# A change to a kernel

A Trainium2 kernel in raw Bass. Each change is traced through the code before it is run; then its result is given, and at the end why.

## The inputs

From the reference program:

~~~python
D_MODEL = 2048
BATCH = 1
SEQ = 512
DEPTH = 1
N_MEM = 256
MEM_HEADS = 4
MEM_HEAD_DIM = 128
MEM_WIDTH = MEM_HEADS * MEM_HEAD_DIM
MLA_HEADS = 8
QK_NOPE = 128
QK_ROPE = 64
V_HEAD = 128
Q_LORA = 512
KV_LORA = 512
ROPE_THETA = 10000.0
MAX_POS_OFFSET = 4096
Q_BLOCK = 128
MLA_WIDTH = MLA_HEADS * V_HEAD
LRU_WIDTH = 1024
LRU_BLOCKS = 8
LRU_BLOCK_DIM = LRU_WIDTH // LRU_BLOCKS
CONV_WIDTH = 4
CONV_PAD_LEFT = 2
LRU_C = 8.0
MIX_WIDTH = MLA_WIDTH + LRU_WIDTH
SPLIT_CQ = Q_LORA
SPLIT_CKV = SPLIT_CQ + KV_LORA
SPLIT_KPE = SPLIT_CKV + QK_ROPE
SPLIT_LRUX = SPLIT_KPE + LRU_WIDTH
IN_WIDTH = SPLIT_LRUX + LRU_WIDTH
PEER_HEADS = 8
N_KEYS = 128
N_EXPERTS = N_KEYS * N_KEYS
PEER_QUERY = 256
PEER_HALF = PEER_QUERY // 2
PEER_TOPK = 16
TOKEN_BLOCK = 128
DN_ALPHA = (2.0 * DEPTH) ** 0.25
DN_BETA = (8.0 * DEPTH) ** -0.25
LN_EPS = 1e-5
RMS_EPS = 1e-6
kernel_name = "hybrid_mla_rglru_peer_encoder"
~~~

The reference program's inputs, by name, type and shape:

~~~text
x: float32 [1, 512, 2048]
mem: float32 [1, 256, 2048]
positions: int32 [1, 512]
in_ln_g: float32 [2048]
in_ln_b: float32 [2048]
w_in: float32 [1, 2048, 3136]
q_norm_g: float32 [1, 512]
w_uq: float32 [1, 512, 1536]
kv_norm_g: float32 [1, 512]
w_ukv: float32 [1, 512, 2048]
conv_w: float32 [1, 4, 1024]
conv_b: float32 [1, 1024]
lru_wa: float32 [1, 2, 8, 128, 128]
lru_ba: float32 [1, 2, 1024]
lru_wx: float32 [1, 2, 8, 128, 128]
lru_bx: float32 [1, 2, 1024]
lru_lambda: float32 [1, 2, 1024]
attn_out_g: float32 [1, 1024]
lru_out_g: float32 [1, 1024]
w_out: float32 [1, 2048, 2048]
ln1_g: float32 [1, 2048]
ln1_b: float32 [1, 2048]
w_mq: float32 [1, 2048, 512]
w_mk: float32 [1, 2048, 512]
w_mv: float32 [1, 2048, 512]
w_mo: float32 [1, 512, 2048]
ln2_g: float32 [1, 2048]
ln2_b: float32 [1, 2048]
w_pq: float32 [1, 2048, 2048]
sub_keys1: float32 [1, 128, 128]
sub_keys2: float32 [1, 128, 128]
peer_u: float32 [1, 16384, 2048]
peer_v: float32 [1, 16384, 2048]
ln3_g: float32 [1, 2048]
ln3_b: float32 [1, 2048]
~~~

## The kernel

This version passes the check below. Parts that the changes do not touch are left out, as marked.

~~~python
import math
from contextlib import ExitStack
import numpy as np
import concourse.bass as bass
from concourse import mybir
F32 = mybir.dt.float32
I32 = mybir.dt.int32
U32 = mybir.dt.uint32
ALU = mybir.AluOpType
ACT = mybir.ActivationFunctionType
AX = mybir.AxisListType.X
P = 128
D = 2048
# ... lines 14 to 22 left out
LW = 1024
NL = LW // P
PH = 8
NK = 128
TOPK = 16
HK = PH * TOPK
HALVES = 2 * PH
CQ, CKV, KPE, LRUX = 512, 1024, 1088, 2112
ALPHA = 2.0 ** 0.25
LN_EPS = 1e-5
RMS_EPS = 1e-6
ATT_SCALE = (NOPE + ROPE) ** -0.5
MEM_SCALE = 128.0 ** -0.5
TW = 1024
NW = 8
BANK = 512
ARENA = 53184
C_CONVW, C_CONVB, C_BA, C_BX, C_LAM, C_QG, C_KVG, C_AG, C_LG, C_FREQ, C_SIGN = 0, 32, 40, 56, 72, 88, 92, 96, 104, 112, 113
NCOL = 114
TWO_PI_A = 6.28125
TWO_PI_B = float(np.float32(round((2 * math.pi - TWO_PI_A) * 2 ** 20) / 2 ** 20))
TWO_PI_C = float(2 * math.pi - TWO_PI_A - TWO_PI_B)
ROUND = 12582912.0
PAIRS = HEADS // 2
OUT_BANK = 2
def score_bank(m):
    return 3 + m % 3
def turn_bank(m):
    return 6 + m % 2
def query_bank(hp, k):
    return (3 * hp + k) % 2
QUAD = [0, 1, 2, 3]
KEY_BANKS = [6, 4, 6, 6]
VALUE_BANK = [6, 0]
DB = 2
DT = DB * P
ET = 4
CH = 2 * TOPK
HC = 2
TG = 32
PW = 2 * TW
SLOTS = 4
TILES = [40, 32, 32, 24]
FIRST = [sum(TILES[:g]) for g in range(4)]
GCAP = max(TILES)
PQ_AFTER = [2, 5, 8, 11]
# ... lines 69 to 75 stand in the diff
    n = k - HALVES_BEFORE
    return 1 + n if n < 4 else 5 + (n - 4) * (POSITIONS - 8) // (2 * RSTEPS - HALVES_BEFORE - 4)
ROUTE_POS = {8: 2, 15: 3}
W_UNITS = ([f"mix0.{h}.{c}" for h in range(2) for c in QUAD] + ["mix2.0a", "b0.q", "mix2.0", "mix2.1a"]
           + [f"b0.wo{c}" for c in QUAD] + ["mix2.1", "b0.pq0", "b0.pq1", "mix231.2", "mix231.3", "mix31.0", "mix31.1", "b0.pq2", "d.q", "b0.pq3a", "b0.pq3"] + [f"d.wo{c}" for c in QUAD]
           + ["b1.q", "d.pq0", "d.pq1a"] + [f"b1.wo{c}" for c in QUAD] + ["d.pq1", "d.pq2", "d.pq3"])
PART_UNITS = {"mix2.0a": 3, "mix2.0": 1, "mix2.1a": 1, "mix2.1": 3,
              "b0.pq3a": 1, "b0.pq3": 3, "d.pq1a": 1, "d.pq1": 3}
for _t in range(TILES[0]):
    W_UNITS.append(f"U0.{_t}")
    if _t in PQ_AFTER:
        W_UNITS.append(f"b1.pq{PQ_AFTER.index(_t)}")
for _g in range(4):
    W_UNITS += [f"V{_g}.{c}.{l}" for c in QUAD for l in range(TILES[_g] // ET)]
    if _g < 3:
        W_UNITS += [f"U{_g + 1}.{t}" for t in range(TILES[_g + 1])]
def weigh_pos(q):
    if q < TILES[0] // 8:
        return (0, 1, 2, 3, 5)[q]
    g = max(k for k in range(4) if FIRST[k] // 8 <= q)
    i = q - FIRST[g] // 8
    start = sum(TILES[:g]) + sum(TILES[1:g])
    return start + 12 + 8 * i if 8 * i + 8 < TILES[g] else start + TILES[g]
GATES_AFTER = {q: 2 * sum(1 for k in range(2 * RSTEPS) if half_pos(k) < weigh_pos(q - 2)) + 5 for q in range(5, NK // 8)}
def pairs_of(unit):
    if unit in PART_UNITS:
        return PART_UNITS[unit]
    if unit[:4] == "mix0":
        return 2
    return 1 if unit[0] in "UV" or ".wo" in unit else 4
W_AT, _n = {}, 0
for _u in W_UNITS:
    _n += pairs_of(_u)
    W_AT[_u] = _n
PE_STEPS = ([f"b0.x1T{q}" for q in QUAD] + ["b0.qT", "b0.sc", "b0.pT", "b0.pv"] + [f"b0.x2T{q}" for q in QUAD]
            + ["b0.pqT0", "b0.key0", "b0.pqT1", "b0.key1"] + [f"d.x1T{g}" for g in range(4)] + ["b0.pqT2"]
            + [f"d.x1T{g}" for g in range(4, 8)] + ["b0.key2", "d.sc0", "d.sc1", "d.pT0", "b0.pqT3", "d.pT1", "b0.key3",
                                                    "d.pv"]
            + [f"b1.x1T{q}" for q in QUAD] + [f"d.x2T{g}" for g in range(4)] + ["b1.qT", "b1.sc"]
            + [f"d.x2T{g}" for g in range(4, 8)]
            + ["b1.pT", "d.key0.0", "d.key0.1", "b1.pv", "d.key1.0", "d.key1.1", "d.key2.0", "d.key2.1"]
            + [f"b1.x2T{q}" for q in QUAD] + ["d.key3.0", "d.key3.1"]
            + [f"b1.{n}{c}" for c in QUAD for n in ("pqT", "key")])
PE_AT = {n: k + 1 for k, n in enumerate(PE_STEPS)}
ACT_STEPS = ([f"b0.x1T{q}" for q in QUAD] + ["b0.q", "b0.qT", "b0.exp", "b0.pT", "b0.pv"]
             + [f"b0.x2T{q}" for q in QUAD] + ["b0.pq0", "b0.pqT0", "b0.key0", "b0.pq1", "b0.pqT1", "b0.key1", "b0.pq2"]
             + [f"d.x1T{g}" for g in range(4)] + ["b0.pqT2"] + [f"d.x1T{g}" for g in range(4, 8)]
             + ["b0.key2", "d.q", "d.exp0", "d.exp1", "b0.pq3", "d.pT0", "b0.pqT3", "d.pT1", "b0.key3", "d.pv"]
             + [f"b1.x1T{q}" for q in QUAD] + ["b1.q"] + [f"d.x2T{g}" for g in range(4)] + ["b1.qT"]
             + [f"d.x2T{g}" for g in range(4, 8)] + ["b1.exp", "d.pq0", "b1.pT", "d.key0.0", "d.key0.1", "b1.pv"]
             + ["d.pq1", "d.key1.0", "d.key1.1", "d.pq2", "d.key2.0", "d.key2.1"] + [f"b1.x2T{q}" for q in QUAD]
             + ["d.pq3", "d.key3.0", "d.key3.1"] + [f"b1.{n}{c}" for c in QUAD for n in ("pq", "pqT", "key")])
ACT_AT = {n: k + 1 for k, n in enumerate(ACT_STEPS)}
DVE_STEPS = ([f"mix0.{c}" for c in QUAD] + ["ln1_0", "b0.max", "b0.prob", "mix2.0"]
             + [f"b0.wo{c}" for c in QUAD] + ["b0.x2", "mix2.1"]
             + [f"mix{b}.{c}" for c in (2, 3) for b in (2, 3, 1)] + ["ln1_2"]
             + [f"mix{b}.{c}" for c in (0, 1) for b in (3, 1)] + ["ln1_3", "ln1_1", "d.max0", "d.max1", "d.prob0", "d.prob1"]
# ... lines 133 to 139 stand in the diff
MORE_U, MORE_V = (26, 2 * HALVES_BEFORE - 22), (22, 2 * HALVES_BEFORE - 26)
def buffer_turns(times):
    last, turns = {}, []
    for r in range(4 * RSTEPS):
        open_now = [e for e in range(len(times)) if any(a <= r < b for a, b in times[e])]
        e = min(open_now, key=lambda k: last.get(k, -1))
        turns.append((e, last.get(e)))
        last[e] = r
    return turns
ALWAYS = (0, 4 * RSTEPS)
U_TURNS = buffer_turns([[ALWAYS], [ALWAYS], [MORE_U, (U2_FROM, 4 * RSTEPS)], [EARLY]])
V_TURNS = buffer_turns([[ALWAYS], [ALWAYS], [(V2_FROM, 4 * RSTEPS)], [MORE_V], [EARLY]])
U2_LATE = min(r for r in range(U2_FROM, 4 * RSTEPS) if U_TURNS[r][0] == 2)
U_MORE_LAST = max(r for r in range(U2_FROM) if U_TURNS[r][0] == 2)
V_MORE_LAST = max(r for r in range(V2_FROM) if V_TURNS[r][0] == 3)
def fills(turns, r):
    return sum(1 for k in range(r + 1) if turns[k][0] == turns[r][0])
def chunk_of(j):
    return j // 8 if j < RSTEPS // 2 else 12 + (j - RSTEPS // 2) // 8
class InOrder:
    def __init__(self, eng, sem):
        self.eng, self.sem, self.base, self.k, self.outer = eng, sem, 0, 0, []
    def __call__(self, ins, tick=None):
        ins.then_inc(self.sem, 1)
        self.k += 1
        self.eng.wait_ge(self.sem, self.base + self.k)
        if tick is not None:
            self.eng.sem_inc(tick, 1)
    def enter(self, i, per):
        self.outer.append((self.base + self.k, per))
        self.base, self.k = self.base + self.k + i * per, 0
    def leave(self, count):
        start, per = self.outer.pop()
        assert self.k == per, (self.k, per)
        self.base, self.k = start + count * per, 0
def build(nc, x, memT, pos, cols_d, w_once, w_mix, w_row, w_feat, wq_pairs, lru_w, keysT, gains, peer_u, peer_v,
          peer_ut, peer_vt, gates_d, out):
    N_ONCE = w_once.shape[0]
    with ExitStack() as ctx:
        def sem(name):
            return ctx.enter_context(nc.semaphore(name))
        base = nc.sbuf_base
        arena = ctx.enter_context(nc.sbuf_tensor("arena", [P, ARENA], F32))
        at0 = [0]
        def place(name, cols, at=None, dt=F32):
            at = at0[0] if at is None else at
# ... lines 186 to 235 left out
        G = place("g", GCAP * DT, 32768)
# ... lines 237 to 240 left out
        assert at0[0] == SC2 and 32768 + GCAP * DT <= SC2
# ... lines 242 to 244 left out
        WS = place("gate staging", NK * TG, SC2)
        WD = [SCR1, place("gates of tiles", 2048, SC2 + D)]
# ... lines 247 to 254 left out
        CA = place("first part", CH, dt=U32)
# ... lines 256 to 261 left out
        S1D, S2D = place("first keys", DB * HK), place("second keys", DB * HK)
# ... lines 263 to 272 left out
        TB = arena[:, at0[0]:at0[0] + 3 * DT]
        assert at0[0] + 3 * DT <= ARENA
# ... lines 275 to 290 left out
            return ps[:, k:k + 2, :].rearrange("p a n -> p (a n)")
        def col(k):
            return COLS[:, k:k + 1]
        def feature(kt):
            return Y4[:, :, bass.ds(kt, 1), :].rearrange("p b a t -> p b (a t)")
        def by_block(v):
            return v.rearrange("p (b t) -> p b t", b=NB)
        def xrow(b):
            return X[:, b * D:(b + 1) * D]
        consts_set = sem("consts_set")
        consts2_set = sem("consts2_set")
        cols_in = sem("cols_in")
        keys_in = sem("keys_in")
        x_in = [sem(f"x_in{b}") for b in range(NB)]
        mem_in = [sem(f"mem_in{e}") for e in range(2)]
        pos_in = sem("pos_in")
        gain0_in, gain1_in, gain2_in, gain3_in = (sem(f"gain{k}_in") for k in range(4))
        w_full = [sem(f"w_full{s}") for s in range(NW)]
        w_used = sem("w_used")
        mem_ev = sem("mem_ev")
        ln0_done = sem("ln0_done")
        x0T_mm, x0T_ev = sem("x0T_mm"), sem("x0T_ev")
        lw_full = [sem(f"lw_full{e}") for e in range(2)]
        r_mm = sem("r_mm")
        xbank_free, gbank_free, rbank_free = sem("xbank_free"), sem("gbank_free"), sem("rbank_free")
        conv_done, lru_done, u_ready = sem("conv_done"), sem("lru_done"), sem("u_ready")
        tanh_done, lam_abs, lam_exp = sem("tanh_done"), sem("lam_abs"), sem("lam_exp")
        angle, rope_tab = sem("angle"), sem("rope_tab")
        l2_ev = sem("l2_ev")
        rms_sq, rms_added, rms_sum = sem("rms_sq"), sem("rms_added"), sem("rms_sum")
        rms_mm, rms_done = sem("rms_mm"), sem("rms_done")
        kr_done = sem("kr_done")
        kv_ev = sem("kv_ev")
        wq_full = sem("wq_full")
        qpe_mm, qn_mm, qn_ev, qr_done = sem("qpe_mm"), sem("qn_mm"), sem("qn_ev"), sem("qr_done")
        qz_set, qpe_read = sem("qz_set"), sem("qpe_read")
        s_mm, nmx_done, exp_done, p_done = sem("s_mm"), sem("nmx_done"), sem("exp_done"), sem("p_done")
        t_mm, pt_ev, pv_mm, o_ev = sem("t_mm"), sem("pt_ev"), sem("pv_mm"), sem("o_ev")
        wb_full = [sem(f"wb_full{s}") for s in range(SLOTS)]
        wb_used = sem("wb_used")
        steps_mm, steps_ev, steps_dv = sem("steps_mm"), sem("steps_ev"), sem("steps_dv")
        u_full = [sem(f"u_full{e}") for e in range(4)]
        v_full = [sem(f"v_full{e}") for e in range(5)]
        u_free, v_free = sem("u_free"), sem("v_free")
        gel_done, act_done = sem("gel_done"), sem("act_done")
        sk_free, idx_ready, top_done, gate_exp, gated = (sem(n) for n in ("sk_free", "idx_ready", "top_done", "gate_exp", "gated"))
# ... lines 337 to 342 stand in the diff
        y_ready, y_out = sem("y_ready"), sem("y_out")
        dve_done, dve_tick, act_tick = sem("dve_done"), sem("dve_tick"), sem("act_tick")
        block = ctx.enter_context(nc.Block())
        @block.sync
        def _(sp):
            half = KT * MEM // 2
            sp.dma_start(MEMT[:, 0:half], memT[:, 0:half]).then_inc(mem_in[0], 16)
            sp.dma_start(W[:, 0:TW], w_once[0]).then_inc(w_full[0], 16)
            sp.dma_start(MEMT[:, half:2 * half], memT[:, half:2 * half]).then_inc(mem_in[1], 16)
            sp.dma_start(COLS, cols_d).then_inc(cols_in, 16)
            for s in range(1, NW):
                sp.dma_start(W[:, s * TW:(s + 1) * TW], w_once[s]).then_inc(w_full[s], 16)
            def load_x(b):
                sp.dma_start(X[:, b * D:(b + 1) * D], x[b * P:(b + 1) * P, :]).then_inc(x_in[b], 16)
            load_x(0)
            sp.dma_start(GAIN_G, gains[0:1, :].partition_broadcast(P)).then_inc(gain0_in, 16)
            sp.dma_start(GAIN_B, gains[1:2, :].partition_broadcast(P)).then_inc(gain0_in, 16)
            for s in range(NW):
                sp.wait_ge(w_used, s + 1)
                sp.dma_start(W[:, s * TW:(s + 1) * TW], w_once[NW + s]).then_inc(w_full[s], 16)
                if s < 3:
                    load_x(s + 1)
            sp.dma_start(KEYS, keysT).then_inc(keys_in, 16)
            sp.dma_start(TMP.bitcast(I32), pos.partition_broadcast(P)).then_inc(pos_in, 16)
            with sp.Fori(2, N_ONCE // NW) as i:
                for s in range(NW):
                    sp.wait_ge(w_used, i * NW + (s - NW + 1))
                    sp.dma_start(W[:, s * TW:(s + 1) * TW],
                                 w_once[bass.ds(i * NW + s, 1), :, :].rearrange("t p n -> p (t n)")
                                 ).then_inc(w_full[s], 16)
            done = N_ONCE // NW * NW
            for t in range(done, N_ONCE):
                sp.wait_ge(w_used, t - NW + 1)
                sp.dma_start(W[:, (t - done) * TW:(t - done + 1) * TW], w_once[t]).then_inc(w_full[t - done], 16)
            at = [0]
            def pair(src, unit):
                n = at[0]
                s = (n + 1) % SLOTS
                if n < SLOTS:
                    sp.wait_ge(w_used, N_ONCE - 2 * SLOTS + 2 + 2 * n)
                else:
                    sp.wait_ge(wb_used, n - SLOTS + 1)
                sp.dma_start(W2[s], src).then_inc(wb_full[s], 16)
                at[0] += 1
                assert at[0] <= W_AT[unit] and at[0] > W_AT[unit] - pairs_of(unit), (unit, at)
            def pairs(src, first, count, unit):
                for k in range(first, first + count):
                    pair(src[k], unit)
            MQ, MO, PQ = 0, 4, 8
            for h in range(2):
                for c in QUAD:
                    pairs(w_mix, 4 * c + 2 * h, 2, f"mix0.{h}.{c}")
            pairs(w_mix, 0, 3, "mix2.0a")
            pairs(w_row, MQ, 4, "b0.q")
            pairs(w_mix, 3, 1, "mix2.0")
            pairs(w_mix, 4, 1, "mix2.1a")
            for c in QUAD:
                pairs(w_row, MO + c, 1, f"b0.wo{c}")
            pairs(w_mix, 5, 3, "mix2.1")
            pairs(w_row, PQ, 4, "b0.pq0")
            pairs(w_row, PQ + 4, 4, "b0.pq1")
            for c in (2, 3):
                pairs(w_mix, 4 * c, 4, f"mix231.{c}")
            for c in (0, 1):
                pairs(w_mix, 4 * c, 4, f"mix31.{c}")
            pairs(w_row, PQ + 8, 4, "b0.pq2")
            pairs(w_feat, 0, 4, "d.q")
            pairs(w_row, PQ + 12, 1, "b0.pq3a")
            pairs(w_row, PQ + 13, 3, "b0.pq3")
            for c in QUAD:
                pairs(w_row, MO + c, 1, f"d.wo{c}")
            pairs(w_row, MQ, 4, "b1.q")
            pairs(w_feat, 4, 4, "d.pq0")
            pairs(w_feat, 8, 1, "d.pq1a")
            for c in QUAD:
                pairs(w_row, MO + c, 1, f"b1.wo{c}")
            pairs(w_feat, 9, 3, "d.pq1")
# ... lines 420 to 447 stand in the diff
                        sp.wait_ge(wb_used, W_AT[f"V2.3.{TILES[2] // ET - 1}"])
                        sp.dma_start(GAIN3_G, gains[6:7, :].partition_broadcast(P)).then_inc(gain3_in, 16)
                        sp.dma_start(GAIN3_B, gains[7:8, :].partition_broadcast(P)).then_inc(gain3_in, 16)
                    start += 2 * TILES[g]
            p = 0
            for g in range(4):
                for t in range(TILES[g]):
                    pair(peer_ut[FIRST[g] + t], f"U{g}.{t}")
                    if g == 0 and t in PQ_AFTER:
                        c = PQ_AFTER.index(t)
                        pairs(w_row, PQ + 4 * c, 4, f"b1.pq{c}")
                    beside(p)
                    p += 1
                for c in QUAD:
                    for l in range(TILES[g] // ET):
                        pair(peer_vt[(FIRST[g] // ET + l) * 4 + c], f"V{g}.{c}.{l}")
                        beside(p)
                        p += 1
            sp.wait_ge(y_ready, 1)
            sp.dma_start(out[0:P, :], ACC).then_inc(y_out, 16)
            sp.wait_ge(y_ready, 2)
            sp.dma_start(out[P:2 * P, :], ACC1).then_inc(y_out, 16)
            for b in (2, 3):
                for half in range(2):
                    sp.wait_ge(y_ready, 2 * b + half - 1)
                    cols = slice(half * D // 2, (half + 1) * D // 2)
                    sp.dma_start(out[b * P:(b + 1) * P, cols], xrow(b)[:, cols]).then_inc(y_out, 16)
            sp.wait_ge(y_out, 16 * 6)
        @block.gpsimd
        def _(pool):
            pool.memset(IDENT, 0.0).then_inc(consts_set, 1)
            pool.memset(ONES, 1.0).then_inc(consts_set, 1)
            for e in range(2):
                pool.memset(LX[e], 0.0).then_inc(consts_set, 1)
            pool.iota(IOTA, pattern=[[1, NK]], base=0, channel_multiplier=0,
                      allow_small_or_imprecise_dtypes=True).then_inc(consts_set, 1)
            pool.wait_ge(consts_set, 5)
            pool.affine_select(out=IDENT, in_=IDENT, compare_op=ALU.not_equal, fill=1.0, base=0,
                               pattern=[[-1, P]], channel_multiplier=1).then_inc(consts2_set, 1)
            for n in range(NL):
                if n >= 2:
                    pool.wait_ge(r_mm, n - 1)
                pool.dma_start(LWT[n % 2], lru_w[n]).then_inc(lw_full[n % 2], 16)
            pool.wait_ge(lru_done, NL + 1)
            pool.dma_start(WQ, wq_pairs[0]).then_inc(wq_full, 16)
            for e in range(2):
# ... lines 494 to 503 left out
            def load_gates(q):
                pool.wait_ge(g_ready, q - 1)
                pool.dma_start(WD[q % 2].rearrange("p (g n) -> p g n", g=DT // TG),
                               gates_d[:, :, q * 8 * TG:(q + 1) * 8 * TG].rearrange("g p n -> p g n")
                               ).then_inc(wd_in_late[q % 2], 16)
            def u_row(r):
# ... lines 510 to 512 left out
                if r == U2_LATE:
                    pool.wait_ge(gates_out, 16 * (DT // TG))
# ... lines 515 to 538 left out
            for j in range(RSTEPS):
                for s in range(4):
# ... lines 541 to 548 left out
                    for q in range(5, NK // 8):
                        if GATES_AFTER[q] == 4 * j + s:
                            load_gates(q)
        @block.tensor
        def _(pe):
# ... lines 554 to 746 left out
            def mix(blocks, banks, first, count, unit):
                for j in range(first, first + count):
# ... lines 749 to 752 left out
            def mix2(c, first, count, part=""):
                told(f"mix0.{c}")
                mix([2], [c], first, count, f"mix2.{c}{part}")
# ... lines 756 to 759 left out
            def from_xt(k, unit, first=0, count=4):
                for j in range(first, first + count):
# ... lines 762 to 824 left out
            def d_features(k, unit, first=0, count=4):
                for f in range(first, first + count):
                    w = wpair()
                    for kt in range(KT):
                        last = pe.matmul(ps[:, k + f // 2, (f % 2) * DT:(f % 2 + 1) * DT], w[:, kt * P:(kt + 1) * P],
                                         XTD[:, kt * DT:(kt + 1) * DT], start=(kt == 0), stop=(kt == KT - 1))
                    used(last, unit)
            def d_scores():
                evicted("d.q")
                for tb in range(DB):
                    for h in range(MH):
                        last = pe.matmul(ps[:, 2 * tb + h // 2, (h % 2) * MEM:(h % 2 + 1) * MEM],
                                         QTD[:, h * DT + tb * P:h * DT + (tb + 1) * P], KM[:, h * MEM:(h + 1) * MEM],
# ... lines 838 to 845 left out
            def d_memory():
                evicted("d.pT1")
                for h in range(MH):
                    for m in range(2):
                        last = pe.matmul(ps[:, 4 + h // 2, (h % 2) * DT:(h % 2 + 1) * DT],
                                         VM[:, m * 512 + h * P:m * 512 + (h + 1) * P],
                                         DPRT[:, (2 * h + m) * DT:(2 * h + m + 1) * DT], start=(m == 0), stop=(m == 1))
                did(last, "d.pv")
                evicted("d.pv")
                for c in QUAD:
                    w = wpair()
                    for tb in range(DB):
                        if c >= 2:
                            told(f"d.wo{c - 2}.{tb}")
                        for kt in range(4):
                            last = pe.matmul(bank((c % 2) * 2 + tb), OTD[:, kt * DT + tb * P:kt * DT + (tb + 1) * P],
# ... lines 862 to 867 left out
            def d_keys(c):
                evicted(f"d.pq{c}")
                for tb in range(DB):
                    for f in range(4):
                        last = pe.matmul(ps[:, KEY_BANKS[c] + tb, f * P:(f + 1) * P],
                                         QF[c % 2][:, f * DT + tb * P:f * DT + (tb + 1) * P],
# ... lines 874 to 959 left out
            def u_tile(g, t, between=None):
# ... lines 961 to 964 left out
                for kt in range(KT):
                    if kt == KT // 2 and between is not None:
                        one_hots(between, 2)
                    last = pe.matmul(ps[:, (e // 2) % 4, (e % 2) * DT:(e % 2 + 1) * DT], w[:, kt * P:(kt + 1) * P],
                                     XTD[:, kt * DT:(kt + 1) * DT], start=(kt == 0), stop=(kt == KT - 1))
                used(last, f"U{g}.{t}")
            def one_hots(first, count):
                for n in range(first, first + count):
# ... lines 973 to 981 left out
            def v_quad(g, c, l):
                if c == 0 and l % 2 == 0:
                    pe.wait_ge(g_ready, FIRST[g] // 8 + l // 2 + 1)
                w = wpair()
                for tb in range(DB):
                    if l == 0 and g * 4 + c < 2:
                        pe.wait_ge(ws_ev, 8 * (DT // TG))
                    elif l == 0:
                        pe.wait_ge(x_added, 2 * (g * 4 + c - 2) + tb + 1)
                    for i in range(4):
                        t = 4 * l + i
                        last = pe.matmul(bank(4 + (c % 2) * 2 + tb), G[:, t * DT + tb * P:t * DT + (tb + 1) * P],
                                         w[:, i * 512:(i + 1) * 512], start=(t == 0), stop=(t == TILES[g] - 1))
                used(last, f"V{g}.{c}.{l}")
            for t in range(TILES[0]):
                if ONEHOT_FROM <= t < ONEHOT_FROM + DT // 16:
# ... lines 998 to 1016 left out
            for g in range(4):
                for c in QUAD:
                    for l in range(TILES[g] // ET):
                        v_quad(g, c, l)
                if g < 3:
                    for t in range(TILES[g + 1]):
# ... lines 1023 to 1025 left out
        def _(act):
# ... lines 1027 to 1050 left out
            with act.Fori(0, NL // 2) as i:
# ... lines 1052 to 1055 left out
                for e in range(2):
# ... lines 1057 to 1063 left out
                    for q in range(4):
                        dst = (R_ + I_)[q]
                        first = C_BA if q < 2 else C_BX
                        last = act.activation(dst, bank(4 + q), ACT.Sigmoid,
                                              bias=COLS[:, bass.ds(i * 2 + (first + (q % 2) * NL + e), 1)])
# ... lines 1069 to 1082 left out
            def squares(first, count, src):
                for r in range(first, first + count):
                    square(r, src[r - first])
# ... lines 1086 to 1206 left out
                act.activation(GATE[:, c * CH:(c + 1) * CH], GATE[:, c * CH:(c + 1) * CH], ACT.Exp).then_inc(gate_exp, 1)
            steps = [0]
            def gelu_rows():
                j = steps[0]
                steps[0] += 1
                act.wait_ge(u_free, 4 * j + 4)
                if j >= 2:
                    act.wait_ge(act_done, j - 1)
                act.activation(GEL[j % 2], DOT[j % 2], ACT.Gelu).then_inc(gel_done, 1)
                if j == RSTEPS // 2:
                    act.activation(ACC1, xrow(1), ACT.Copy, scale=ALPHA).then_inc(acc_ready, 1)
            def stage_gates(n):
                act.wait_ge(oh_mm, n + 1)
                i = n % 8
                if n == 0:
                    act.wait_ge(u_free, U_MORE_LAST + 1)
                    act.wait_ge(v_free, V_MORE_LAST + 1)
                elif i == 0:
                    act.wait_ge(gates_out, 2 * n)
                evict(WS.rearrange("p (a t) -> p a t", t=TG)[:, :, 4 * i:4 * i + 4],
                      bank(4 + n % 4).rearrange("p (t a) -> p a t", t=4)).then_inc(ws_ev, 1)
            def gelu_dense(g, t):
                act.wait_ge(wb_used, W_AT[f"U{g}.{t + 1}"])
                e = FIRST[g] + t
                act.activation(G[:, t * DT:(t + 2) * DT], bank((e // 2) % 4), ACT.Gelu).then_inc(gl_done, 1)
            def dense_probs_turned(tb):
                product(f"d.pT{tb}")
                did(evict(DPRT.rearrange("p (n t) -> p n t", n=8)[:, :, tb * P:(tb + 1) * P],
                          two_banks(2 * tb).rearrange("p (n t) -> p n t", n=8)), f"d.pT{tb}")
            queries(0)
            queries_turned(0)
            exps("b0.max", PR, 6, 0, "b0.exp")
            probs_turned(0)
            values_of(0)
            turned(0, "x2T")
            pq(0, 0)
            pq_turned(0, 0)
            keys(0, 0)
            act.activation(ACC, xrow(0), ACT.Copy, scale=ALPHA).then_inc(acc_ready, 1)
            pq(0, 1)
            pq_turned(0, 1)
            keys(0, 1)
            gate_exps(0)
            gelu_rows()
            gate_exps(1)
# ... lines 1252 to 1258 stand in the diff
            d_turned("x1T", 1)
# ... lines 1260 to 1265 stand in the diff
            pq(0, 3)
            dense_probs_turned(0)
            pq_turned(0, 3)
            dense_probs_turned(1)
            keys(0, 3)
            gelu_rows()
            product("d.pv")
            did(evict(OTD, two_banks(4)), "d.pv")
            gate_exps(3)
            queries(1)
            d_turned("x2T", 0)
            queries_turned(1)
            d_turned("x2T", 1)
            exps("b1.max", PR, 6, 0, "b1.exp")
            gelu_rows()
            d_pq(0)
            probs_turned(1)
            d_keys(0, 0)
            d_keys(0, 1)
            values_of(1)
            gelu_rows()
            gate_exps(4)
            d_pq(1)
            d_keys(1, 0)
            d_keys(1, 1)
            gelu_rows()
            d_pq(2)
            d_keys(2, 0)
            d_keys(2, 1)
            turned(1, "x2T")
            gate_exps(5)
            gelu_rows()
            d_pq(3)
            d_keys(3, 0)
            gate_exps(6)
            gelu_rows()
            d_keys(3, 1)
            gelu_dense(0, 0)
            gate_exps(7)
            pq(1, 0)
            gelu_rows()
            gelu_dense(0, 2)
            pq_turned(1, 0)
            keys(1, 0)
            gelu_dense(0, 4)
            gate_exps(8)
            pq(1, 1)
            gelu_rows()
            pq_turned(1, 1)
            gelu_dense(0, 6)
            keys(1, 1)
            gate_exps(9)
            pq(1, 2)
            gelu_rows()
            gelu_dense(0, 8)
            pq_turned(1, 2)
            keys(1, 2)
            gelu_dense(0, 10)
            gate_exps(10)
            pq(1, 3)
            pq_turned(1, 3)
            gelu_dense(0, 12)
            keys(1, 3)
            gate_exps(11)
            gelu_rows()
            gelu_dense(0, 14)
            act.wait_ge(tb_mm, 1)
            turn = two_banks(4)
            evict(TB, turn[:, 0:3 * DT]).then_inc(tb_ev, 1)
            t = ONEHOT_FROM // 2 * 2 - 2
            for n in range(DT // 4):
                if n % 8 == 1:
                    gelu_dense(0, t)
                    t += 2
                if n in GELU_AT:
                    gelu_rows()
                stage_gates(n)
            gelu_rows()
            for t in range(t, TILES[0], 2):
                gelu_dense(0, t)
                if t == TILES[0] - 6:
                    gate_exps(12)
            gate_exps(13)
            assert steps[0] == ROWS_BEFORE, steps
            def rows_until(p):
                while steps[0] < RSTEPS and half_pos(2 * steps[0] - 1) <= p:
# ... lines 1352 to 1360 stand in the diff
                    for t in range(TILES[g + 1]):
                        if t % 2:
                            gelu_dense(g + 1, t - 1)
                        rows_until(p)
                        p += 1
            rows_until(POSITIONS)
            assert order == ACT_STEPS and steps[0] == RSTEPS
        @block.vector
        def _(dve):
            link = InOrder(dve, dve_done)
            def tick():
                dve.sem_inc(dve_tick, 1)
            def rsqrt(y, v, t):
                link(dve.tensor_scalar(y.bitcast(I32), v.bitcast(I32), 1, None, ALU.logical_shift_right))
                link(dve.tensor_scalar(y.bitcast(I32), y.bitcast(I32), -1.0, float(0x5f3759df), ALU.mult, ALU.add))
                for _ in range(3):
                    link(dve.tensor_tensor(t, y, y, ALU.mult))
                    link(dve.tensor_tensor(t, t, v, ALU.mult))
                    link(dve.tensor_scalar(t, t, -0.5, 1.5, ALU.mult, ALU.add))
                    link(dve.tensor_tensor(y, y, t, ALU.mult))
            def norm(src, dst, gain, bias, hold=None):
                for k in range(4):
                    last = dve.bn_stats(STATS[:, 6 * k:6 * k + 6], src[:, k * 512:(k + 1) * 512])
                link(last, hold)
                link(dve.bn_aggr(MV, STATS))
                link(dve.tensor_scalar(MV[:, 1:2], MV[:, 1:2], LN_EPS, None, ALU.add))
                rsqrt(RSTD, MV[:, 1:2], NEWTON)
                link(dve.scalar_tensor_tensor(out=dst, in0=src, scalar=MV[:, 0:1], in1=gain, op0=ALU.subtract, op1=ALU.mult))
                return dve.scalar_tensor_tensor(out=dst, in0=dst, scalar=RSTD, in1=bias, op0=ALU.mult, op1=ALU.add)
            dve.sem_inc(conv_done, 2)
            dve.sem_inc(lru_done, 1)
            lam = COLS[:, C_LAM:C_LAM + 16]
            dve.wait_ge(cols_in, 16)
            dve.scalar_tensor_tensor(out=LM[0], in0=lam, scalar=-1.0, in1=lam, op0=ALU.mult, op1=ALU.max
                                     ).then_inc(lam_abs, 1)
            link(dve.tensor_scalar(LM[2], lam, -4.0, 0.0, ALU.mult, ALU.max))
            dve.wait_ge(lam_exp, 1)
            link(dve.tensor_scalar(LM[3], LM[1], 2.0, None, ALU.add))
            link(dve.reciprocal(LM[4], LM[3]))
            link(dve.tensor_tensor(LM[3], LM[1], LM[4], ALU.mult))
            link(dve.tensor_tensor(LM[4], LM[3], LM[3], ALU.mult))
            link(dve.tensor_scalar(LM[5], LM[4], 1.0 / 15, None, ALU.mult))
            for odd in (13, 11, 9, 7, 5, 3):
                link(dve.scalar_tensor_tensor(out=LM[5], in0=LM[5], scalar=1.0 / odd, in1=LM[4],
                                              op0=ALU.add, op1=ALU.mult))
            link(dve.scalar_tensor_tensor(out=LM[5], in0=LM[5], scalar=1.0, in1=LM[3], op0=ALU.add, op1=ALU.mult))
# ... lines 1407 to 1471 left out
            def rms_add(first, r):
                dve.wait_ge(rms_sq, r + 1)
                link(dve.tensor_tensor(TMP2, SQ[first % 2] if r == first + 1 else TMP2, SQ[r % 2], ALU.add))
                dve.sem_inc(rms_added, 2 if r == first + 1 else 1)
# ... lines 1476 to 1485 left out
            def rms(n, first, b, count, gains_at, region):
                for r in range(first + 1, first + count):
                    rms_add(first, r)
# ... lines 1489 to 1661 left out
            def some_rows(n):
                for k in range(rows[0], rows[0] + n):
                    row(k)
                rows[0] += n
# ... lines 1666 to 1677 left out
            def weigh(q, i):
                dve.wait_ge(gl_done, 4 * q + 4)
                if q < 5:
                    dve.wait_ge(wd_in[q % 2], 16 * (q // 2 + 1))
                else:
                    dve.wait_ge(wd_in_late[q % 2], 16 * ((q - 5) // 2 + 1))
                g = G[:, i * 8 * DT:(i + 1) * 8 * DT].rearrange("p (e g t) -> p e g t", e=8, t=TG)
                dve.tensor_tensor(g, g, WD[q % 2].rearrange("p (g e t) -> p e g t", e=8, t=TG), ALU.mult
                                  ).then_inc(g_ready, 1)
            def add_dense(g, c):
                dve.wait_ge(wb_used, W_AT[f"V{g}.{c}.{TILES[g] // ET - 1}"])
                for tb in range(DB):
                    xs = X[:, (2 + tb) * D + c * 512:(2 + tb) * D + (c + 1) * 512]
                    add = bank(4 + (c % 2) * 2 + tb)
                    if g == 0:
                        last = dve.scalar_tensor_tensor(out=xs, in0=xs, scalar=ALPHA, in1=add, op0=ALU.mult, op1=ALU.add)
                    else:
                        last = dve.tensor_tensor(xs, xs, add, ALU.add)
                    last.then_inc(x_added, 1)
            def d_route(n, between):
                b, c = 2 + n % 2, n // 2 - 2
                best_keys(n, f"d.key{c}.{n % 2}")
                some_rows(between)
                best_pairs(b, c)
            def d_gates(n):
                gates(n, 2 + n % 2, n // 2 - 2)
            dve.wait_ge(gain1_in, 32)
            dve.wait_ge(gain2_in, 32)
            for c in QUAD:
                add_mix(0, c, c, f"mix0.1.{c}")
            first_norm(0, "mix0.3")
            biggest(6, 0, "b0.sc", "b0.max")
            probs(PR, 0, "b0.exp", "b0.prob")
            add_mix(2, 0, 0, "mix2.0")
            for c in QUAD:
                add_memory(0, c, 4 + c, f"b0.wo{c}", f"b0.wo{c}")
            layer_norm(0, "b0.wo3", GAIN_G, GAIN_B, "b0.x2")
            add_mix(2, 1, 1, "mix2.1")
            best_keys(0, "b0.key0")
            best_pairs(0, 0)
            best_keys(1, "b0.key1")
            dot(0)
            dot(1)
            best_pairs(0, 1)
            dot(2)
            dot(3)
            gates(0, 0, 0)
            some_rows(2)
            gates(1, 0, 1)
# ... lines 1727 to 1747 stand in the diff
            for tb in range(DB):
                probs(DPR[:, tb * 1024:(tb + 1) * 1024], 1 + tb, f"d.exp{tb}", f"d.prob{tb}")
            best_keys(3, "b0.key3")
            some_rows(2)
            for c in QUAD:
                for tb in range(DB):
                    add_memory(2 + tb, c, (c % 2) * 2 + tb, f"d.wo{c}", f"d.wo{c}.{tb}")
                if c == 0:
                    best_pairs(0, 3)
            dve.wait_ge(gain2_in, 64)
            layer_norm(2, "d.wo3.0", GAIN_G, GAIN_B, "d.x2_0")
            layer_norm(3, "d.wo3.1", GAIN_G, GAIN_B, "d.x2_1")
            gates(3, 0, 3)
            biggest(6, 0, "b1.sc", "b1.max")
            probs(PR, 0, "b1.exp", "b1.prob")
            some_rows(6)
            d_route(4, 2)
            for c in QUAD:
                add_memory(1, c, 4 + c, f"b1.wo{c}", f"b1.wo{c}")
            layer_norm(1, "b1.wo3", GAIN_G, GAIN_B, "b1.x2")
            some_rows(2)
            d_gates(4)
            d_route(5, 2)
            d_gates(5)
            some_rows(2)
            for n in range(6, 12):
                d_route(n, 2)
                if n < 10:
                    some_rows(2)
                d_gates(n)
            some_rows(2)
            dve.wait_ge(tb_ev, 1)
            for n in range(DT // 4):
                one_hot_vectors(n)
                if n % 4 == 1:
                    row_ahead(rows[0])
                if n % 4 == 3:
                    row_add(rows[0])
                    rows[0] += 1
            best_keys(12, "b1.key0")
            best_pairs(1, 0)
            some_rows(2)
            gates(12, 1, 0)
            best_keys(13, "b1.key1")
            best_pairs(1, 1)
            assert rows[0] == 2 * HALVES_BEFORE, rows
            def rows_until(p):
                while rows[0] < 4 * RSTEPS and half_pos(rows[0] // 2) <= p:
                    some_rows(2)
# ... lines 1797 to 1810 left out
            for g in range(4):
                first = FIRST[g] // 8
                for c in QUAD:
# ... lines 1814 to 1817 left out
                    for l in range(TILES[g] // ET):
                        if c == 0:
                            for i in range(TILES[g] // 8):
                                if weigh_pos(first + i) == p:
                                    weigh(first + i, i)
# ... lines 1823 to 1831 left out
                if g < 3:
                    for t in range(TILES[g + 1]):
                        for i in range(TILES[g + 1] // 8):
# ... lines 1835 to 1855 left out
def kernel(**a):
# ... lines 1857 to 1871 left out
    for n in range(0, NL, 2):
        for first in (KPE, LRUX):
            for m in (n, n + 1):
                once.append(tiles(w_in[:, first + m * P:first + (m + 1) * P]))
    for first in (CQ, 0):
        for j in range(4):
            once.append(tiles(w_in[:, first + j * P:first + (j + 1) * P]))
# ... lines 1879 to 1919 left out
    gates_d = nc.dram_tensor("dense_gates", (DT // TG, P, NK * TG), F32, kind="Internal").ap()
    build(nc, *args, gates_d, out)
    r = run(nc, [arrays], core_ids=[0])
    return r.results[0]["y"].reshape(1, S, D)
~~~

## The check

Each version is built for the chip and then run in the instruction-level simulator with its race detector on. The run must end, and the outputs must be finite and agree with the reference within bounds. A version can fail by a data race, a semaphore race, a deadlock, NaN or inf, wrong values, a read of memory that it has not written, or a refusal by the build. The simulator fills memory that was never written with NaN and refuses most reads of bytes that still belong to an earlier tile.

## Change 1, to the kernel above

~~~diff
--- before.py
+++ after.py
@@ -69,7 +69,7 @@
 TURN_AFTER = 17
 ONEHOT_FROM = 19
 RSTEPS = 2 * HK // 4
-HALVES_BEFORE = 38
+HALVES_BEFORE = 37
 ROWS_BEFORE = HALVES_BEFORE // 2 + 1
 POSITIONS = sum(TILES) - TILES[0] + sum(TILES)
 def half_pos(k):
@@ -133,7 +133,7 @@
              + [f"d.wo{c}.{tb}" for c in QUAD for tb in range(DB)] + ["d.x2_0", "d.x2_1", "b1.max", "b1.prob"]
              + [f"b1.wo{c}" for c in QUAD] + ["b1.x2"])
 DVE_AT = {n: k + 1 for k, n in enumerate(DVE_STEPS)}
-GELU_AT = [16 * k + 8 for k in range(4)]
+GELU_AT = [16 * k for k in range(1, 4)]
 U2_FROM = 2 * HALVES_BEFORE + 6
 V2_FROM = 2 * HALVES_BEFORE + 30
 EARLY = (0, 16)
@@ -337,6 +337,7 @@
         tb_mm, tb_ev = sem("tb_mm"), sem("tb_ev")
         hots_ready, oh_mm = sem("hots_ready"), sem("oh_mm")
         ws_ev, gates_out = sem("ws_ev"), sem("gates_out")
+        gates_first = sem("gates_first")
         wd_in = [sem(f"wd_in{e}") for e in range(2)]
         wd_in_late = [sem(f"wd_in_late{e}") for e in range(2)]
         gl_done, g_ready, x_added, acc_ready = sem("gl_done"), sem("g_ready"), sem("x_added"), sem("acc_ready")
@@ -420,28 +421,27 @@
             for c in (2, 3):
                 pairs(w_feat, 4 + 4 * c, 4, f"d.pq{c}")
             def load_gates(q):
-                if q >= 2:
-                    sp.wait_ge(g_ready, q - 1)
                 sp.dma_start(WD[q % 2].rearrange("p (g n) -> p g n", g=DT // TG),
                              gates_d[:, :, q * 8 * TG:(q + 1) * 8 * TG].rearrange("g p n -> p g n")
                              ).then_inc(wd_in[q % 2], 16)
             def store_gates(k):
                 sp.wait_ge(ws_ev, 8 * k + 8)
-                sp.dma_start(gates_d[k], WS).then_inc(gates_out, 16)
+                if k < DT // TG - 1:
+                    sp.dma_start(gates_d[k], WS).then_inc(gates_out, 16)
+                else:
+                    first = 8 * TG
+                    sp.dma_start(gates_d[k][:, 0:first], WS[:, 0:first]).then_inc(gates_first, 16)
+                    sp.dma_start(gates_d[k][:, first:], WS[:, first:]).then_inc(gates_out, 16)
             def beside(p):
                 for k in range(DT // TG):
                     if p == ONEHOT_FROM + 2 * k + SLOTS:
                         store_gates(k)
                         if k == DT // TG - 1:
+                            sp.wait_ge(gates_first, 16)
+                            sp.wait_ge(gates_out, 16 * (DT // TG - 1))
+                            load_gates(0)
                             sp.wait_ge(gates_out, 16 * (DT // TG))
-                            load_gates(0)
                             load_gates(1)
-                if p == TILES[0] + 3:
-                    load_gates(2)
-                if p == TILES[0] + 4:
-                    load_gates(3)
-                if p == TILES[0] + 6:
-                    load_gates(4)
                 start = 0
                 for g in range(4):
                     if p == start + 2 * TILES[g] + SLOTS and g == 2:
@@ -1252,7 +1252,6 @@
             gelu_rows()
             gelu_rows()
             gelu_rows()
-            gelu_rows()
             pq(0, 2)
             d_turned("x1T", 0)
             pq_turned(0, 2)
@@ -1260,6 +1259,7 @@
             keys(0, 2)
             product("d.q")
             did(evict(QTD, two_banks(6)), "d.q")
+            gelu_rows()
             gate_exps(2)
             for tb in range(DB):
                 exps(f"d.max{tb}", DPR[:, tb * 1024:(tb + 1) * 1024], 2 * tb, 1 + tb, f"d.exp{tb}")
@@ -1352,9 +1352,16 @@
                     gelu_rows()
                 if p in ROUTE_POS:
                     gate_exps(12 + ROUTE_POS[p])
+            def load_gates(q):
+                act.wait_ge(g_ready, q - 1)
+                act.dma_start(WD[q % 2].rearrange("p (g n) -> p g n", g=DT // TG),
+                              gates_d[:, :, q * 8 * TG:(q + 1) * 8 * TG].rearrange("g p n -> p g n")
+                              ).then_inc(wd_in[q % 2], 16)
             p = 0
             for g in range(4):
                 for _ in range(TILES[g]):
+                    if p in (1, 2, 4):
+                        load_gates({1: 2, 2: 3, 4: 4}[p])
                     rows_until(p)
                     p += 1
                 if g < 3:
@@ -1727,21 +1734,21 @@
             some_rows(2)
             for k, b in enumerate((2, 3, 1)):
                 add_mix(b, 2, k, "mix231.2")
-            some_rows(6)
+            some_rows(4)
             for k, b in enumerate((2, 3, 1)):
                 add_mix(b, 3, 3 + k, "mix231.3")
             first_norm(2, "mix2.3")
             some_rows(2)
             for k, b in enumerate((3, 1)):
                 add_mix(b, 0, 6 + k, "mix31.0")
-            some_rows(6)
+            some_rows(4)
             for k, b in enumerate((3, 1)):
                 add_mix(b, 1, k, "mix31.1")
             first_norm(3, "mix3.1")
             first_norm(1, "mix1.1")
             best_keys(2, "b0.key2")
             best_pairs(0, 2)
-            some_rows(2)
+            some_rows(4)
             for tb in range(DB):
                 biggest(2 * tb, 1 + tb, f"d.sc{tb}", f"d.max{tb}")
             gates(2, 0, 2)
~~~

### Trace

1. The diff, hunk by hunk.
 - `HALVES_BEFORE` 38 -> 37: `ROWS_BEFORE` 20 -> 19, `U2_FROM` 82 -> 80, `V2_FROM` 106 -> 104, `MORE_U` (26,52), `MORE_V` (22,48), buffer turns, `GATES_AFTER`.
 - `GELU_AT`: [8,24,40,56] -> [16,32,48].
 - New semaphore `gates_first`.
 - SP: the last store of `WS` to `gates_d[7]` is split; columns 0:256 count on `gates_first`, 256:4096 on `gates_out`. `load_gates(0)` waits `gates_first` 16 and `gates_out` 112; `load_gates(1)` waits `gates_out` 128. Loads 2, 3, 4 leave SP.
 - ACT: one `gelu_rows()` goes from the early run, one comes after `d.q`.
 - ACT: loads 2, 3, 4 are issued at p = 1, 2, 4 after `act.wait_ge(g_ready, q - 1)`.
 - DVE: `some_rows` 6, 6, 2 become 4, 4, 4.

2. Do the builder's counts hold? DVE rows: 2 + 2 + 4 + 2 + 4 + 4 = 18, then 2 -> 20, 6 -> 26, 2 -> 28, 2 -> 30, 2 -> 32, 2 -> 34. The loop over n = 6..11 adds 12 + 8 -> 54, then 2 -> 56, the one-hot loop adds 64/4 = 16 -> 72, the last 2 -> 74. `rows[0] == 2 * HALVES_BEFORE` = 74 holds. ACT steps: 1 + 3 + 1 after `d.q` = 5; ten more up to the one after `gate_exps(11)` = 15; three from `GELU_AT` = 18; one after the loop = 19. The assertion on `ROWS_BEFORE` = 19 holds.

3. Can the moved `gelu_rows` lock up? The four opening `dot` calls, and rows running four dots ahead, mean that step j, with `u_free` 4j+4, needs row 4j-1. The body of `row` is left out; this reading fits the printed counts. Step 3 needs row 11, now in rows 10-13, ahead of `mix31.1`; row 12 then needs step 3. Step 4 needs row 15, after `best_keys(2, "b0.key2")`; ACT has already run `keys(0, 2)`. Row 16 needs step 4, so ACT must pass `d.q`. That product uses the x1 features of blocks 2 and 3, whose norms precede row 14, and banks 6 and 7, whose `mix31.0` sums were added earlier. The next DVE step, `d.max0`, comes after `d.q` on PE. No cycle appears; the PE lines in between are left out.

4. Do the early extra buffers close in time? The last rows in `MORE_U` and `MORE_V` are at most 51 and 47. `stage_gates(0)` waits `U_MORE_LAST + 1` and `V_MORE_LAST + 1`. These dots and sums fall before DVE row 56, where the one-hot loop begins. This closes.

5. Is `sp.wait_ge(gates_out, 16 * (DT // TG - 1))` ambiguous, since the second half of the last store also increments `gates_out`? The wait is for 112. SP issued that store after `ws_ev` 64. ACT staged n = 56..63 only after `gates_out` >= 2*56 = 112. So stores 0 to 6 had all completed before the last store was issued. The wait is met by exactly those seven; no semaphore race here.

6. `load_gates(0)` reads columns 0:256 of all eight groups. Groups 0-6 are covered by 112, and group 7's 0:256 by `gates_first`. Its target `WD[0]` is `SCR1`, outside `WS`. Ordered. `load_gates(1)` reads 256:512 and writes `WD[1]` at SC2+2048, over the upper half of `WS`; the second part of the store has been awaited by 128. Ordered.

7. `load_gates(2)` on ACT reads `gates_d[:, :, 512:768]`, which includes group 7, written by `sp.dma_start(gates_d[k][:, first:], WS[:, first:]).then_inc(gates_out, 16)`. What orders the read after that write? At p = 1 ACT waits `g_ready` >= 1. The first increment is from `weigh(0)`, which waits `gl_done` 4 and `wd_in[0]` 16. That 16 comes from load 0, which SP issues before its wait for 128. So the chain covers `gates_first` and 112, not the second part. `weigh(1)`, through `wd_in[1]`, would cover it, but raises `g_ready` only to 2.

8. Is there another path to ACT at p = 1? `stage_gates` waits at most 112. `rows_until(0)` runs nothing: step 19 is tied to `half_pos(37)` = 1. The pool waits for 128 at `U2_LATE`; could that reach DVE before `weigh(0)`? U buffers 0 and 1 alone are open for rows 52 to 79, so the gather of row 79 must await the release of row 77's buffer, whose dot is run by DVE row 73. Everything row 73 needs is therefore issued before the gather of row 80, and row 74 sits at p = 1, after `weigh(0)` at p = 0. No path from 128 reaches `g_ready` 1. The Trainium skill's page on DMA states that DMAs are not ordered by queue or engine, only by the completion semaphore. The DRAM read on ACT's queue and the DRAM write on SP's queue are unordered.

9. Loads 3 and 4: load 3 waits `g_ready` 2, hence `weigh(1)`, hence load 1, which followed 128. Load 4 waits 3. Both are ordered. Reuse of `WD[0]` by load 2 is guarded by `weigh(0)`, and `wd_in` targets 16, 32, 48 are each preceded by the earlier count. Lock-up: `weigh(2)` at p = 2 needs rows of p <= 1; row 76 comes after it and needs step 19, which ACT issues at p = 1. No cycle.

10. Who else relied on `gates_out` 128 meaning that all of `WS` had been read? The pool: `if r == U2_LATE: pool.wait_ge(gates_out, 16 * (DT // TG))`. `U2_LATE` is 80, since buffer 2 then has the oldest last turn. `stage_gates(0)` waits for U buffer 2 and V buffer 3 before writing `WS`, so those buffers appear to lie under it. `WD[1]` takes the upper half, which leaves the lower half, SC2 to SC2+2048, for U buffer 2. The placement line is left out, so this is inference. If it holds, the gather writes `WS[:, 0:256]` while only `gates_first` tells when those columns have been read, and the pool never waits on it. The same page says a later DMA's completion says nothing about an earlier one's. A second unordered pair.

11. Weighing. Counts, builder assertions and the traced waits hold, and the values come out right in ordinary timing. The first fault is the unordered pair on `gates_d[7][:, 512:768]`, established by printed lines; the second, on the low columns of `WS`, rests on a placement left out. Neither depends on a wait shown to be ambiguous. The forecast is a data race, with doubt only about how strictly DRAM accesses are tracked.

Verdict before the run: it fails with a data race (chance of passing: 15 in 100).

### Result

The version passed the check. It also gave the right result on a Trainium2 chip.

## Why change 1 passed

A near version deadlocked:

~~~text
DeadlockException: Deadlock detected!
simulate(): machine quiescent with 13 timeline(s) still parked — deadlock:
  Core 0: ACT waits for DVE, DVE waits for ACT.
  The program has branches, so an instruction said to be still to come may never run.
  Core 0: ACT is stuck at I-9735 (EventSemaphore, just before kernel.py:1215): u_free (Sem182) is 18 and must be >= 20. DVE I-15301 (ISA, kernel.py:1640) would add 1, but comes 58 instructions after I-11846, where DVE is stuck; 237 more instructions would add to it.
[cut]
~~~

From that version to this one:

~~~diff
--- before.py
+++ after.py
@@ -1253,5 +1253,4 @@
             gelu_rows()
             gelu_rows()
-            gelu_rows()
             pq(0, 2)
             d_turned("x1T", 0)
@@ -1261,4 +1260,5 @@
             product("d.q")
             did(evict(QTD, two_banks(6)), "d.q")
+            gelu_rows()
             gate_exps(2)
             for tb in range(DB):
~~~

A tight place is the gelu step that ACT now takes after `d.q`. Step j waits `u_free` 4j+4, so step 4 needs 20. On DVE the four opening dots and 2+2+4+2+4 = 14 rows, one dot each, give 18 before `best_keys(2, "b0.key2")`; the next come in `some_rows(4)` after it. In the near version the fifth `gelu_rows()` stood before `pq(0, 2)`. ACT was parked with "u_free (Sem182) is 18 and must be >= 20" before it could run `keys(0, 2)`, on which DVE was likely waiting (the message, as printed, gives no source line for I-11846, where DVE is stuck). With the call after `evict(QTD, two_banks(6))`, ACT passes `keys(0, 2)` first and DVE reaches 20. The rule comes from the code and the message.

The split store also holds. SP issues the `first:` part before `load_gates(0)`. Both span 128 partitions in their slowest dimension, so both use k = 16 engines. The DMA page says the semaphore increment lands only after every earlier write of that SDMA engine. Hence `wd_in[0]` at 16, which `weigh(0)` awaits, implies that the `first:` part has landed before `g_ready` 1 lets ACT issue load 2. That the checker credits this ordering is likely, since no message says so.

The trace in hindsight. Step 7 went wrong. It took `wd_in[0]` to cover only `gates_first` and 112. It did not check the DMA page's strongly ordered increment or count the engines: the `first:` store and load 0 both have 128 partitions outermost, both are issued by SP in that order, and 16 on the load's semaphore therefore includes the store's writes on every engine. Step 8 sought another path that was not needed, cited the rule that DMAs are not ordered by queue or engine, and concluded falsely that the read and the write are unordered.

Step 10's second pair is in the passing version and closes likewise: `gates_out` 128 needs the later store's increments on all 16 engines, after the `gates_first` part's writes there, and so after its reads of `WS[:, 0:256]`. The rule that step 10 quoted is given on the page for a later DMA with k = 1 after an earlier one with k = 16, which is not the case here. Step 11 fell with both.

Step 3 was right, and its rows are the near version's deadlock: dot 19 belongs to row 15, beyond `b0.key2`. Steps 2 and 5 recount correctly.

To carry over. When a DMA read lacks a wait on an earlier DMA write, check whether a later DMA that is awaited in full was issued after that write on the same HWDGE queue with all 16 engines in both. When row calls move, recount `u_free` against each gelu step up to the next DVE wait on ACT.
